# A change to a kernel

A Trainium2 kernel in raw Bass. Each change is traced through the code before it is run; then its result is given, and at the end why.

## The inputs

From the reference program:

~~~python
D_MODEL = 1024
BATCH = 1
SEQ = 512
DEPTH = 1
GLA_HEADS = 4
GLA_KEY_DIM = D_MODEL // 2
GLA_VALUE_DIM = D_MODEL
GLA_HEAD_K = GLA_KEY_DIM // GLA_HEADS
GLA_HEAD_V = GLA_VALUE_DIM // GLA_HEADS
GATE_RANK = 16
GATE_NORMALIZER = 16.0
CHUNK = 64
POOL_GROUPS = 4
POOL_WIDTH = D_MODEL // 2
POOL_GROUP_W = POOL_WIDTH // POOL_GROUPS
POOL_OUT_GROUP_W = D_MODEL // POOL_GROUPS
POOL_WINDOWS = (2, 4, 8, 16)
N_BRANCHES = 2
D_FF = -(-8 * D_MODEL // (3 * 256)) * 256
IN_WIDTH = 2 * GLA_KEY_DIM + 2 * GLA_VALUE_DIM + 2 * GATE_RANK + POOL_WIDTH + N_BRANCHES * D_MODEL
EPS = 1e-6
ATTN_HEADS = 8
ATTN_HEAD_DIM = 64
ATTN_WIDTH = ATTN_HEADS * ATTN_HEAD_DIM
DILATED_PATTERNS = ((128, 1), (512, 4), (2048, 16))
ATTN_BLOCK = 128
N_BUCKETS = 32
MAX_DISTANCE = 2048
NEG_INF = -1e30
HGRN_HEADS = 8
HGRN_KEY_DIM = 128
HGRN_VAL_DIM = 128
HGRN_FDIM = HGRN_HEADS * HGRN_KEY_DIM
HGRN_WIDTH = HGRN_HEADS * HGRN_VAL_DIM
HGRN_CHUNK = 64
_drawn_inputs = setup_inputs
def setup_inputs(seed=0):
    out = dict(first_inputs(seed))
    for name, value in second_inputs(seed + 1).items():
        if name != "x":
            out[name + "_2"] = value
    return out
def setup_inputs(seed=0):
    import zlib
    import numpy as np
    out = dict(_drawn_inputs(seed))
    spreads = {}
    factors = {'b_decay_fwd': 5.754,
     'b_decay_bwd': 5.541,
     'gla_norm': 3.584,
     'b_ada_2': 3.353,
     'norm_g_2': 2.896,
     'hgrn_onorm_g_2': 4.064,
     'hgrn_lb_2': 5.58}
    for name, (base, spread) in spreads.items():
        noise = np.random.default_rng([zlib.crc32(name.encode()), seed]).standard_normal(out[name].shape)
        drawn = base * np.exp(spread * noise) if base else spread * noise
        out[name] = __import__('jax').numpy.asarray(drawn.astype(out[name].dtype))
    for name, factor in factors.items():
        out[name] = (out[name] * factor).astype(out[name].dtype)
    return out
~~~

## The kernel

This version passes the check below. Parts that the changes do not touch are left out, as marked.

~~~python
import concourse.bass as bass
from concourse import mybir
from contextlib import ExitStack
import numpy as np
P = 128
DM = 1024
L = 512
KT = DM // P
TT = L // P
# ... lines 10 to 15 stand in the diff
D_FF = 2816
FT = D_FF // P
A_HEADS, AE = 8, 64
Q_ORDER = (3, 0, 2, 1)
AW = A_HEADS * AE
H_HEADS = 8
N_BUCKETS, MAX_DISTANCE = 32, 2048
# ... lines 23 to 28 left out
C_LR = 3072
C_U = C_LR + 2 * RANK
# ... lines 31 to 37 left out
U_LR, U_HEAD, U_C, U_POOL, U_BR, U_OUT = 0, 1, 17, 23, 24, 28
# ... lines 39 to 83 left out
def build(nc, inp, out):
# ... lines 85 to 89 left out
    def at(name, kb, shape, dt=f32):
        return nc.alloc_sbuf_tensor_at(name, shape, dt, offset=BASE + int(kb * KB))
    raw = at("raw", 0, [P, 2, 16 * P])
    whi = at("whi", 16, [P, 2, 16 * P], f32r)
    wlo = at("wlo", 32, [P, 2, 16 * P], f32r)
    hhi = at("hhi", 48, [P, KT, L], f32r)
    hlo = at("hlo", 64, [P, KT, L], f32r)
# ... lines 97 to 118 left out
    A0 = 101.5
    mid_col = small[:, 0:8]
    silu_c = small[:, 8:16]
    g2_col = small[:, 16:24]
    xnat = at("xnat", A0 + 16, [P, TT, DM])
    grow = at("grow", A0 + 33, [KT, P])
    vrow = at("vrow", A0 + 32, [P, P])
# ... lines 126 to 139 stand in the diff
    gr = at("gr", A0 + 54, [P, 2, L])
    qe, ke = at("qe", A0 + 58, [P, 2, L]), at("ke", A0 + 62, [P, 2, L])
    kd = at("kd", A0 + 66, [P, 2, L])
    ex = at("ex", A0 + 70, [P, 3, L])
    kdT = at("kdT", A0 + 76, [P, 2, TT, P])
    ga_sc = at("ga_sc", A0 + 80, [P, TT, P])
# ... lines 146 to 189 left out
    with ctx:
        acc = [ctx.enter_context(nc.psum_tensor(f"acc{b}", [P, L], f32)) for b in range(4)]
        M = [ctx.enter_context(nc.psum_tensor(f"mid{b}", [P, L], f32)) for b in range(4)]
        def sem(name):
            return ctx.enter_context(nc.semaphore(name))
        s_acc_free = [sem(f"acc_free{b}") for b in range(4)]
        s_unit_in = [sem(f"unit_in{b}") for b in range(2)]
        s_ada_in = [sem(f"ada_in{b}") for b in range(2)]
        s_a_out = sem("a_out")
        s_a_tr = sem("a_tr")
        s_acc_full = sem("acc_full")
# ... lines 201 to 222 left out
        s_apv = sem("apv")
# ... lines 224 to 234 left out
        s_der = sem("der")
# ... lines 236 to 242 left out
        s_gfin = sem("gfin")
# ... lines 244 to 264 left out
        s_h_out = sem("h_out")
        s_h_rs = sem("h_rs")
# ... lines 267 to 277 left out
        s_kd_tr = sem("kd_tr")
        s_kv = sem("kv")
        s_la = sem("la")
        s_la_abs = sem("la_abs")
        s_la_exp = sem("la_exp")
        s_la_ln = sem("la_ln")
# ... lines 284 to 289 stand in the diff
        s_merge_hi = sem("merge_hi")
        s_merge_lo = sem("merge_lo")
        s_merged = sem("merged")
        s_mod = sem("mod")
        s_n_hi = sem("n_hi")
        s_n_lo = sem("n_lo")
# ... lines 296 to 298 left out
        s_norm_lo = sem("norm_lo")
# ... lines 300 to 323 left out
        s_unit_hi = sem("unit_hi")
        s_unit_lo = sem("unit_lo")
# ... lines 326 to 330 left out
        s_wup_in = sem("wup_in")
        s_xT = sem("xT")
        s_x_back = sem("x_back")
        s_x_in = [sem(f"x_in{t}") for t in range(TT)]
# ... lines 335 to 341 left out
        def later(n):
            return not isinstance(n, int) or n > 0
# ... lines 344 to 349 left out
        def cols(t, k):
            return t[:, ds(k, 1), :].rearrange("p a n -> p (a n)") if not isinstance(k, int) else t[:, k, :]
        def col(t, k):
            return t[:, ds(k, 1)] if not isinstance(k, int) else t[:, k:k + 1]
        def vtile(v):
            return v.rearrange("p (a b) -> p a b", b=P)
        def used_before(u, lin=None):
            if isinstance(u, int) and lin is None:
                return first_tile(u - 1) if u >= 2 else 0
            return lin
        def split_hi(act, u, slot, n=16 * P, lin=None):
            act.wait_ge(s_unit_in[slot], unit_count(u, slot))
            if later(used_before(u, lin)):
                act.wait_ge(s_acc_full, used_before(u, lin))
            nc.scalar.activation(whi[:, slot, 0:n], raw[:, slot, 0:n], ACT.Copy).then_inc(s_unit_hi, 1)
        def split_lo(pool, u, slot, n=16 * P):
            pool.wait_ge(s_unit_hi, u + 1)
# ... lines 367 to 373 stand in the diff
        def pe_tile(bank, slot, j, nk, ncol, xh, xl):
            for k in range(nk):
                h = whi[:, slot, k * ncol + j * P:k * ncol + (j + 1) * P]
                lo = wlo[:, slot, k * ncol + j * P:k * ncol + (j + 1) * P]
                nc.tensor.matmul(acc[bank][:, :], h, xh[:, k, :], start=(k == 0), stop=False)
                nc.tensor.matmul(acc[bank][:, :], h, xl[:, k, :], start=False, stop=False)
                last = nc.tensor.matmul(acc[bank][:, :], lo, xh[:, k, :], start=False, stop=(k == nk - 1))
            last.then_inc(s_acc_full, 1)
        def pe_part(bank, slot, j, k0, k1):
            for k in range(k0, k1):
                ws = slice(k * 2 * P + j * P, k * 2 * P + (j + 1) * P)
                nc.tensor.matmul(acc[bank][:, :], whi[:, slot, ws], hhi[:, k, :], start=(k == 0), stop=False)
                nc.tensor.matmul(acc[bank][:, :], whi[:, slot, ws], hlo[:, k, :], start=False, stop=False)
                last = nc.tensor.matmul(acc[bank][:, :], wlo[:, slot, ws], hhi[:, k, :], start=False,
                                        stop=(k == KT - 1))
            if k1 == KT:
                last.then_inc(s_acc_full, 1)
        def pe_values(bank, slot, pair, xh, xl):
            for t in (2 * pair, 2 * pair + 1):
                o = acc[bank][:, (t % 2) * DV:(t % 2 + 1) * DV]
                for k in range(KT):
                    h, lo = whi[:, slot, k * DV:(k + 1) * DV], wlo[:, slot, k * DV:(k + 1) * DV]
                    xs = slice(t * P, (t + 1) * P)
# ... lines 397 to 399 left out
            last.then_inc(s_acc_full, 1)
        def kview(w, c0, n):
            return w.rearrange("(k p) n -> p k n", p=P)[:, :, ds(c0, n)]
        def rawk(slot, nk, ncol, j0=0, n=None):
            return raw[:, slot, 0:nk * ncol].rearrange("p (k n) -> p k n", k=nk)[:, :, j0:j0 + (n or ncol)]
        def TL(u0, c, per=0, i=0):
            t = first_tile(u0) + c
            if isinstance(i, int):
                t += per * i
                return t % 4, t + 1, t // 4
            return t % 4, t + 1 + i * per, t // 4 + i * (per // 4)
        def moved(u0, c, per=0, i=0):
            b, _, free = TL(u0, c, per, i)
            return s_acc_free[b], free + 1
        w_in, w_in2 = inp["w_in"][0], inp["w_in_2"][0]
        w_fin, w_fout = inp["w_ffn_in"][0], inp["w_ffn_out"][0]
# ... lines 416 to 422 left out
        def row_load(eng, name, r):
            v = inp[name]
# ... lines 425 to 429 left out
        def _(sp):
            def load(u, slot, src, nk=KT, ncol=2 * P):
                raw_free(sp, u)
                sp.dma_start(rawk(slot, nk, ncol), src).then_inc(s_unit_in[slot], 32)
            def load_pair(u, slot, w, ca, cb):
                raw_free(sp, u)
                sp.dma_start(rawk(slot, KT, 2 * P, 0, P), kview(w, ca, P)).then_inc(s_unit_in[slot], 16)
                sp.dma_start(rawk(slot, KT, 2 * P, P, P), kview(w, cb, P)).then_inc(s_unit_in[slot], 16)
            xn = inp["x"][0].rearrange("(t p) d -> t p d", p=P)
# ... lines 439 to 445 stand in the diff
            def head_loads(h, u):
                load_pair(u, 1, w_in, C_Q + h * DK, C_K + h * DK)
                load(u + 1, 0, kview(w_in, C_GA + h * 256, 256))
                load(u + 2, 1, kview(w_in, C_V + h * DV, 256))
                load(u + 3, 0, kview(w_in, C_R + h * DV, 256))
            head_loads(0, 1)
            with sp.Fori(1, GLA_HEADS) as h:
                head_loads(h, h * 4 + 1)
            for j in range(2):
                load(U_C + j, (U_C + j) % 2, kview(w_in, C_U + j * 256, 256))
            for j in range(4):
                load(U_C + 2 + j, (U_C + j) % 2, kview(w_in, C_GB + j * 256, 256))
            load(U_POOL, U_POOL % 2, inp["w_pool_group"][0].rearrange("g p n -> p g n"), nk=NG)
            for j in range(4):
                load(U_BR + j, j % 2, kview(inp["w_branch_gla"][0], j * 256, 256))
            sp.wait_ge(s_o_lo, KT)
            for t in range(TT):
                sp.dma_start(xnat[:, t, :], xn[t]).then_inc(s_x_back, 16)
            for j in range(4):
                load(U_OUT + j, j % 2, kview(inp["w_out"][0], j * 256, 256))
            def ada_load(n, slot):
                if later(n - 1):
                    sp.wait_ge(s_ada_used, n - 1)
                sp.dma_start(ada[:, slot, :, :], kview(inp["w_ada_2"][0], n * P, P)).then_inc(s_ada_in[slot], 16)
            for j in range(2):
                load_pair(U_FIN + j, j, w_fin, j * P, j * P + D_FF)
            sp.wait_ge(*moved(U_OUT, KT - 1))
            for j in range(2):
                ada_load(j, j)
            with sp.Fori(1, FT // 2) as i:
# ... lines 476 to 478 left out
            def ffn_out_load(i, j):
                u, half = U_FOUT + j + i * 4, FT // 2
                raw_free(sp, u)
                src = w_fout[(j % 2) * half * P:(j % 2 + 1) * half * P, :]
                sp.dma_start(rawk(j % 2, half, P), kview(src, i * 256 + (j // 2) * P, P))\
                    .then_inc(s_unit_in[j % 2], 32)
# ... lines 485 to 497 left out
            sp.wait_ge(s_norm_lo, nth(2) + KT)
            sp.wait_ge(s_bias_out, 16)
# ... lines 500 to 513 left out
            for t in (0, 2, 1, 3):
                if t < 2:
                    sp.wait_ge(s_y_dve, t + 1)
                else:
                    sp.wait_ge(s_y_act, t - 1)
                sp.dma_start(out[0, t * P:(t + 1) * P, :], ynat[:, t, :]).then_inc(s_y_out, 16)
            sp.wait_ge(s_y_out, 16 * TT)
        @block.scalar
        def _(act):
            A = nc.scalar.activation
            LN_EXP = "natural_log_exp_and_others"
            act.dma_start(grow[:, :], inp["norm_mix"][0].rearrange("(r p) -> r p", p=P)).then_inc(s_gain_in, 16)
# ... lines 526 to 529 left out
            def norm_rs(n):
# ... lines 531 to 534 left out
                A(nrs[:, :], nrs[:, :], ACT.Exp, scale=-0.5).then_inc(s_norm_rs, 1)
            def norm_hi(n, split, shift=False):
                for k in range(KT):
# ... lines 538 to 540 left out
                    if shift:
                        A(hhi[:, k, :], nht[:, k % 2, :], ACT.Identity, bias=mod[:, k:k + 1])\
                            .then_inc(s_norm_hi, 1)
                    else:
                        A(hhi[:, k, :], nht[:, k % 2, :], ACT.Copy).then_inc(s_norm_hi, 1)
            nc.scalar.preload_act_table_set(LN_EXP)
            act.wait_ge(s_eps, 1)
            for t in range(TT):
                act.wait_ge(s_x_in[t], 16)
# ... lines 550 to 552 left out
                  accum_out=xss[:, t:t + 1]).then_inc(s_x_rms, 1)
                act.wait_ge(s_x_rms, 3 * t + 1)
                A(xrs[:, t:t + 1], xss[:, t:t + 1], ACT.Ln, bias=eps_col[:, :], scale=1.0 / DM).then_inc(s_x_rms, 1)
                act.wait_ge(s_x_rms, 3 * t + 2)
                A(xrs[:, t:t + 1], xrs[:, t:t + 1], ACT.Exp, scale=-0.5).then_inc(s_x_rms, 1)
                if t == 0:
# ... lines 559 to 565 stand in the diff
                    .then_inc(s_norm_hi, 1)
# ... lines 567 to 573 stand in the diff
            A(brow[:, 0:L], M[3][0:A_HEADS, :], ACT.Copy).then_inc(s_bias_row, 1)
            A(brow[:, L:BW], M[2][0:A_HEADS, 0:BW - L], ACT.Copy).then_inc(s_bias_row, 1)
# ... lines 576 to 583 stand in the diff
                    act.wait_ge(s_la, i - 1)
                t = lt[:, 0, i % 2, :]
                A(t, M[i % 4][:, :], ACT.Abs, bias=vcol[:, R_BF + i:R_BF + i + 1]).then_inc(s_la_abs, 1)
                act.wait_ge(s_la_abs, i + 1)
                A(t, t, ACT.Exp, scale=-1.0).then_inc(s_la_exp, 1)
                act.wait_ge(s_la_exp, i + 1)
                A(t, t, ACT.Ln, bias=1.0).then_inc(s_la_ln, 1)
            act.wait_ge(s_bias_row, 2)
            act.dma_start(bias_dram, brow[:, :]).then_inc(s_bias_out, 16)
# ... lines 593 to 605 stand in the diff
                    act.wait_ge(s_acc_full, full)
                    A(cols(sig_ga, h * 2 + c), acc[b][:, :], ACT.Sigmoid).then_inc(s_acc_free[b], 1)
            def head_evict_v(h):
                for c in range(2):
                    b, full, _ = TL(U_HEAD, 4 + c, 8, h)
                    act.wait_ge(s_acc_full, full)
                    act.wait_ge(s_bias_out, 16)
                    A(gv[:, 2 * c:2 * c + 2, :].rearrange("p t v -> p (t v)"), acc[b][:, :], ACT.Copy)\
                        .then_inc(s_acc_free[b], 1)
            def head_evict_r(h):
                for c in range(2):
                    b, full, _ = TL(U_HEAD, 6 + c, 8, h)
                    act.wait_ge(s_acc_full, full)
                    if later(h):
                        act.wait_ge(s_gfin, h * 2 + 1)
                    A(gr[:, c, :], acc[b][:, :], ACT.Sigmoid).then_inc(s_r_sig, 1)
            def derive(h):
                for d in range(2):
# ... lines 624 to 626 left out
                    if later(h * 6 + 3 * d):
                        act.wait_ge(s_der, h * 6 + 3 * d)
                    A(ex[:, 0, :], b, ACT.Exp, scale=1.0 / 16).then_inc(s_gex, 1)
                    A(ex[:, 1, :], b, ACT.Exp, scale=-1.0 / 16).then_inc(s_gex, 1)
                    A(dec[:, d, :], last, ACT.Exp, scale=1.0 / 16).then_inc(s_gdec, 1)
                    act.wait_ge(s_gdf, h * 2 + d + 1)
                    A(ex[:, 2, :], ex[:, 2, :], ACT.Exp, scale=1.0 / 16).then_inc(s_gex, 1)
            def gla_kdT(g):
                for d in range(2):
                    act.wait_ge(s_kd_tr, g * 2 + d + 1)
                    A(kdT[:, d, :, :].rearrange("p t k -> p (t k)"), M[d][:, :], ACT.Copy).then_inc(s_kdT, 1)
# ... lines 638 to 641 left out
            def gla_rs(g):
                nc.scalar.preload_act_table_set(LN_EXP)
                act.wait_ge(s_gsum, g + 1)
                A(ex[:, 2, :], M[2][:, :], ACT.Ln, bias=eps_col[:, :]).then_inc(s_gln, 1)
                act.wait_ge(s_gln, g + 1)
                A(ex[:, 2, :], ex[:, 2, :], ACT.Exp, scale=-0.5).then_inc(s_grs, 1)
# ... lines 648 to 654 stand in the diff
            head_split(0, 3)
            head_evict_r(0)
            derive(0)
            with act.Fori(1, GLA_HEADS) as h:
                g = h - 1
                head_split(h, 0)
                head_evict_qk(h)
# ... lines 662 to 672 left out
            for j in range(2):
                split_hi(act, U_C + j + 1, (U_C + j + 1) % 2)
                for c in range(2):
                    b, full, _ = TL(U_C, 2 * j + c)
                    act.wait_ge(s_acc_full, full)
                    act.wait_ge(s_upad_zero, 1)
                    A(upad[:, 2 * j + c, PAD:PAD + L], acc[b][:, :], ACT.Copy).then_inc(s_acc_free[b], 1)
                if j == 0:
                    gla_kdT(g)
            for j in range(4):
                split_hi(act, U_C + 3 + j, (U_C + 3 + j) % 2, 4 * 2 * P if j == 3 else 16 * P)
# ... lines 684 to 687 left out
                if j == 2:
                    for m in range(NG):
                        act.wait_ge(s_gfin, 2 * GLA_HEADS + 1)
                        act.wait_ge(s_pooled, m + 1)
                        A(phi[:, m, :], upad[:, m, PAD:PAD + L], ACT.Copy).then_inc(s_p_hi, 1)
                for c in range(2):
                    b, full, _ = TL(U_C, 4 + 2 * j + c)
                    act.wait_ge(s_acc_full, full)
                    act.wait_ge(s_der, 6 * GLA_HEADS)
                    A(gbm[:, 2 * j + c, :], acc[b][:, :], ACT.Sigmoid).then_inc(s_acc_free[b], 1)
            split_hi(act, U_BR, U_BR % 2)
            act.wait_ge(s_acc_full, first_tile(U_POOL))
            for k in range(KT):
                act.wait_ge(s_gfin, 2 * GLA_HEADS + 1)
                A(hhi[:, k, :], o_all[:, k, :], ACT.Copy).then_inc(s_o_hi, 1)
            for j in range(4):
                split_hi(act, U_BR + j + 1, (U_BR + j + 1) % 2)
                for c in range(2):
                    k = 2 * j + c
                    act.wait_ge(s_merged, k + 1)
                    A(mhi[:, k, :], sig_ga[:, k, :], ACT.Copy).then_inc(s_merge_hi, 1)
            act.wait_ge(s_merge_lo, KT)
            for j in range(4):
                for k in (2 * j, 2 * j + 1):
                    act.wait_ge(s_x_tr, k + 1)
                    A(xres[:, k, :], M[k % 4][:, :], ACT.Copy).then_inc(s_x_res, 1)
# ... lines 714 to 720 left out
            def ffn_tile(i, j):
                b, full, _ = TL(U_FIN, 2 * j, 4, i)
                act.wait_ge(s_acc_full, full)
                A(fsg[:, j, :], acc[b][:, :], ACT.Sigmoid).then_inc(s_f_sig, 1)
                bu, _, free = TL(U_FIN, 2 * j + 1, 4, i)
                act.wait_ge(s_acc_free[bu], free + 1)
                A(cols(ahi, i * 2 + j), faa[:, j, :], ACT.Copy).then_inc(s_f_hi, 1)
# ... lines 728 to 736 left out
            with act.Fori(0, 4) as i:
                for j in range(4):
                    v = U_FOUT + 1 + j
                    split_hi(act, v + i * 4, v % 2, FT // 2 * P if j < 3 else 16 * P, lin=first_tile(v - 1) + i * 4)
                    if j % 2:
# ... lines 742 to 746 left out
                        A(fsg[:, 1, :], cols(xres, k), ACT.Square, scale=col(vcol, k + R_NFIN)).then_inc(s_mid_sq, 1)
# ... lines 748 to 755 left out
            A(nsq[:, 1, :], nsq[:, 1, :], ACT.Exp, scale=-0.5).then_inc(s_mid_step, 1)
# ... lines 757 to 759 left out
            def att_copy(i, c, dst, scale=1.0):
                b, full, _ = TL(U_ATT, c, 4, i)
                act.wait_ge(s_acc_full, full)
                A(dst[:, :], acc[b][:, :], ACT.Copy, scale=scale).then_inc(s_acc_free[b], 1)
# ... lines 764 to 768 left out
            def att_evict1(i):
# ... lines 770 to 772 left out
                b, full, _ = TL(U_ATT, 3, 4, i)
                act.wait_ge(s_acc_full, full)
                if later(i):
                    act.wait_ge(s_a_out, i + 1)
                A(az[:, :], acc[b][:, :], ACT.Sigmoid).then_inc(s_az_sig, 1)
            def att_vt(g):
                act.wait_ge(s_av_tr, g + 1)
                A(avt[:, :, :].rearrange("p t v -> p (t v)"), M[1][:, :], ACT.Copy).then_inc(s_avt, 1)
# ... lines 781 to 787 left out
            def att_pt(g):
                if later(g):
                    act.wait_ge(s_apv, g + 1)
# ... lines 791 to 818 left out
            def hg_evict_f(h):
                b, full, _ = TL(U_HG, 1, 4, h)
                act.wait_ge(s_acc_full, full)
                if later(h):
                    act.wait_ge(s_h_b, h)
                A(hf[:, :], acc[b][:, :], ACT.Sigmoid).then_inc(s_acc_free[b], 1)
            def hg_evict_q(h):
                b, full, _ = TL(U_HG, 0, 4, h)
                act.wait_ge(s_acc_full, full)
# ... lines 828 to 832 left out
            def hg_evict_i(g):
                b, full, _ = TL(U_HG, 2, 4, g)
                act.wait_ge(s_acc_full, full)
                if not later(g):
                    act.wait_ge(s_av_tr, A_HEADS // 2)
                A(hi_[:, :], acc[b][:, :], ACT.Copy).then_inc(s_acc_free[b], 1)
            def hg_evict_z(g):
                b, full, _ = TL(U_HG, 3, 4, g)
                act.wait_ge(s_acc_full, full)
                if later(g):
                    act.wait_ge(s_h_out, g + 1)
                else:
                    act.wait_ge(s_a_out, A_HEADS // 2 + 1)
# ... lines 846 to 862 left out
            def hg_copies(g):
                act.wait_ge(s_h_itr, g + 1)
                A(hit[:, :, :].rearrange("p t v -> p (t v)"), M[0][:, :], ACT.Copy).then_inc(s_h_cp, 1)
                act.wait_ge(s_h_ktr, g + 1)
                A(hkT[:, :, :].rearrange("p t k -> p (t k)"), M[1][:, :], ACT.Copy).then_inc(s_h_cp, 1)
# ... lines 868 to 870 left out
            def hg_rs(g):
# ... lines 872 to 874 left out
                A(hrs[:, :], hrs[:, :], ACT.Exp, scale=-0.5).then_inc(s_h_rs, 1)
# ... lines 876 to 882 left out
            def gate_evict(k):
                b, full, _ = TL(U_G2, k)
                act.wait_ge(s_acc_full, full)
                A((sga if k < KT else sgb)[:, k % KT, :], acc[b][:, :], ACT.Sigmoid).then_inc(s_acc_free[b], 1)
# ... lines 887 to 916 left out
            for j in range(2, 8):
                split_hi(act, U_G2 + j + 1, (j + 1) % 2)
# ... lines 919 to 922 left out
                if j == 5:
                    act.wait_ge(s_h_out, H_HEADS + 1)
                    for k in range(AW // P):
                        A(oahi[:, k, :], oa[:, k, :], ACT.Copy).then_inc(s_oa_hi, 1)
            for k in range(KT):
                A(hhi[:, k, :], ob[:, k, :], ACT.Copy).then_inc(s_ob_hi, 1)
            for u in range(U_BA, U_OUT2):
                split_hi(act, u + 1, (u + 1) % 2)
                if u >= U_BB:
                    for c in range(2):
                        k = 2 * (u - U_BB) + c
                        act.wait_ge(s_merge2, k + 1)
                        A(nhi[:, k, :], sgb[:, k, :], ACT.Copy).then_inc(s_n_hi, 1)
            def out_tile(k):
                act.wait_ge(*moved(U_OUT2, k))
                norm_square(2, k)
                A(yT[:, k, :], xres[:, k, :], ACT.Copy, scale=vcol[:, R_FG + k:R_FG + k + 1]).then_inc(s_yT, 1)
            for u in range(U_OUT2, U_END - 1):
                split_hi(act, u + 1, (u + 1) % 2)
# ... lines 942 to 949 left out
            A(xrs, xss, ACT.Exp, scale=-0.5).then_inc(s_norm_rs, 1)
            act.wait_ge(s_norm_rs, 3)
            act.wait_ge(s_y_nat, KT)
            for t in (2, 3):
                A(ynat[:, t, :], ynat[:, t, :], ACT.Copy, scale=xrs[:, t:t + 1]).then_inc(s_y_act, 1)
        @block.vector
        def _(dve):
# ... lines 957 to 963 stand in the diff
            V.memset(one_col[:, :], 1.0).then_inc(s_means, 1)
            for t, width in ((mean_dm, DM), (mean_dv, DV), (mean_p, P)):
                V.memset(t[:, :], 1.0 / width).then_inc(s_means, 1)
            V.memset(rst[:, :], 1.0).then_inc(s_rst, 1)
            dve.wait_ge(s_rst, 1)
            V.memset(rst[:, :].rearrange("p (n c) -> p n c", c=CHUNK)[:, :, 0], 0.0).then_inc(s_rst, 1)
# ... lines 970 to 978 left out
            def norm_split(n, g, rs=nrs, shift=False):
                def low(k):
                    dve.wait_ge(s_norm_hi, nth(n + 1) + k + 1)
                    h = hhi[:, k, :].bitcast(f32)
                    if shift:
                        V.scalar_tensor_tensor(hlo[:, k, :], nht[:, k % 2, :], mod[:, k:k + 1], h, ALU.add,
                                               ALU.subtract).then_inc(s_norm_lo, 1)
                    else:
                        V.tensor_tensor(hlo[:, k, :], nht[:, k % 2, :], h, ALU.subtract).then_inc(s_norm_lo, 1)
                for k in range(KT):
                    if k > 1:
                        dve.wait_ge(s_norm_lo, nth(n + 1) + k - 1)
# ... lines 991 to 999 left out
            for k in range(KT):
                dve.wait_ge(s_norm_hi, k + 1)
                V.scalar_tensor_tensor(hlo[:, k, :], x_bank(k)[:, :], vcol[:, R_NM + k:R_NM + k + 1],
                                       hhi[:, k, :].bitcast(f32), ALU.mult, ALU.subtract).then_inc(s_norm_lo, 1)
# ... lines 1004 to 1032 left out
            def gla_derive(h):
                dve.wait_ge(*moved(U_HEAD, 0, 8, h))
                dve.wait_ge(*moved(U_HEAD, 1, 8, h))
                dve.wait_ge(s_b_ready, 8)
                for d in range(2):
# ... lines 1038 to 1040 left out
                    if later(h * 6 + 3 * d):
                        dve.wait_ge(s_der, h * 6 + 3 * d)
# ... lines 1043 to 1045 left out
                    V.tensor_tensor(qe[:, d, :], gq[:, :], ex[:, 0, :], ALU.mult).then_inc(s_der, 1)
                    dve.wait_ge(s_gex, h * 6 + 3 * d + 2)
                    V.tensor_tensor(ke[:, d, :], gk[:, :], ex[:, 1, :], ALU.mult).then_inc(s_der, 1)
                    dve.wait_ge(s_gex, h * 6 + 3 * d + 3)
                    V.tensor_tensor(kd[:, d, :], gk[:, :], ex[:, 2, :], ALU.mult).then_inc(s_der, 1)
            def head_r(h):
                for c in range(2):
                    b, _, _ = TL(U_HEAD, 6 + c, 8, h)
                    dve.wait_ge(s_r_sig, h * 2 + c + 1)
                    V.tensor_tensor(gr[:, c, :], gr[:, c, :], acc[b][:, :], ALU.mult).then_inc(s_acc_free[b], 1)
# ... lines 1056 to 1081 left out
            def gla_final(g):
# ... lines 1083 to 1086 left out
                for j in range(2):
                    b, _, free = TL(U_HEAD, 6 + j, 8, g)
                    dve.wait_ge(s_gt, g * 2 + j + 1)
                    dve.wait_ge(s_acc_free[b], free + 1)
                    V.tensor_tensor(cols(o_all, g * 2 + j), ex[:, j, :], gr[:, j, :], ALU.mult)\
                        .then_inc(s_gfin, 1)
# ... lines 1093 to 1106 left out
            for m, w in enumerate(POOL_WINDOWS):
# ... lines 1108 to 1115 left out
                while step < w:
                    n -= step
                    dst = (ptmp, ptmp2)[flip][:, 0:n]
                    V.tensor_tensor(dst, src[:, 0:n], src[:, step:step + n], ALU.add).then_inc(s_pool_add, 1)
# ... lines 1120 to 1137 left out
            dve.wait_ge(s_gfin, 2 * GLA_HEADS + 1)
# ... lines 1139 to 1145 left out
            for k in range(KT):
                b, full, free = TL(U_POOL, k)
                dve.wait_ge(s_acc_full, full)
                dve.wait_ge(*moved(U_C, 4 + k))
                V.scalar_tensor_tensor(gbm[:, k, :], acc[b][:, :], vcol[:, R_PS + k:R_PS + k + 1], gbm[:, k, :],
                                       ALU.mult, ALU.mult).then_inc(s_acc_free[b], 1)
# ... lines 1152 to 1154 left out
            for k in range(KT):
                b, full, free = TL(U_BR, k)
                dve.wait_ge(s_acc_full, full)
                V.tensor_tensor(sig_ga[:, k, :], sig_ga[:, k, :], acc[b][:, :], ALU.mult)\
                    .then_inc(s_acc_free[b], 1)
                dve.wait_ge(s_acc_free[b], free + 1)
# ... lines 1161 to 1165 left out
            for k in range(KT):
                b, full, free = TL(U_OUT, k)
                dve.wait_ge(s_acc_full, full)
                dve.wait_ge(s_x_res, k + 1)
                V.tensor_tensor(xres[:, k, :], xres[:, k, :], acc[b][:, :], ALU.add).then_inc(s_acc_free[b], 1)
# ... lines 1171 to 1173 left out
            def ada_tile(n, slot):
                w = ada[:, slot, :, :]
                dve.wait_ge(s_ada_in[slot], (n - slot) * 8 + 16)
# ... lines 1177 to 1185 left out
            with dve.Fori(0, FT // 2) as i:
                for j in range(2):
                    ada_tile(i * 2 + j, j)
                    bg, _, gfree = TL(U_FIN, 2 * j, 4, i)
# ... lines 1190 to 1204 left out
            def ffn_out(i):
                for j in range(4):
                    b, full, _ = TL(U_FOUT, j, 4, i)
# ... lines 1208 to 1266 left out
            def att_out(g):
                dve.wait_ge(s_apv, g + 2)
                b, _, free = TL(U_ATT, 3, 4, g)
                dve.wait_ge(s_acc_free[b], free + 1)
                V.tensor_tensor(cols(oa, g), az[:, :], M[2][:, :], ALU.mult).then_inc(s_a_out, 1)
            def att_z(i):
                b, _, _ = TL(U_ATT, 3, 4, i)
                dve.wait_ge(s_az_sig, i + 1)
                V.tensor_tensor(az[:, :], az[:, :], acc[b][:, :], ALU.mult).then_inc(s_acc_free[b], 1)
# ... lines 1276 to 1287 left out
            def hg_gate(dst, sigmoid, c, h):
                b, _, _ = TL(U_HG, c, 4, h)
                dve.wait_ge(sigmoid, h + 1)
                V.tensor_tensor(dst[:, :], dst[:, :], acc[b][:, :], ALU.mult).then_inc(s_acc_free[b], 1)
# ... lines 1292 to 1359 left out
            def hg_final(g):
                dve.wait_ge(s_h_rs, g + 2)
# ... lines 1362 to 1364 left out
                b, _, free = TL(U_HG, 3, 4, g)
                dve.wait_ge(s_acc_free[b], free + 1)
                V.tensor_tensor(cols(ob, g), hsq[:, :], hz[:, :], ALU.mult).then_inc(s_h_out, 1)
# ... lines 1368 to 1387 left out
            for k in range(KT):
                dve.wait_ge(s_ob_hi, k + 1)
                V.tensor_tensor(hlo[:, k, :], ob[:, k, :], hhi[:, k, :].bitcast(f32), ALU.subtract)\
                    .then_inc(s_ob_lo, 1)
            for k in range(KT):
                b, full, _ = TL(U_BA, k)
                dve.wait_ge(s_acc_full, full)
                dve.wait_ge(*moved(U_G2, k))
                V.tensor_tensor(sga[:, k, :], sga[:, k, :], acc[b][:, :], ALU.mult).then_inc(s_acc_free[b], 1)
            for k in range(KT):
                b, full, free = TL(U_BB, k)
                dve.wait_ge(s_acc_full, full)
                dve.wait_ge(*moved(U_G2, KT + k))
                V.tensor_tensor(sgb[:, k, :], sgb[:, k, :], acc[b][:, :], ALU.mult).then_inc(s_acc_free[b], 1)
                dve.wait_ge(s_acc_free[b], free + 1)
# ... lines 1403 to 1413 left out
            for k in range(KT):
                for m in {4: (0, 1), 5: (2,), 6: (3,), 7: (4, 5)}.get(k, ()):
                    y_evict(m)
                b, full, _ = TL(U_OUT2, k)
                dve.wait_ge(s_acc_full, full)
                V.scalar_tensor_tensor(xres[:, k, :], acc[b][:, :], mod[:, 2 * KT + k:2 * KT + k + 1], xres[:, k, :],
                                       ALU.mult, ALU.add).then_inc(s_acc_free[b], 1)
# ... lines 1421 to 1426 left out
                V.tensor_scalar(ynat[:, t, :], ynat[:, t, :], xrs[:, t:t + 1], None, ALU.mult).then_inc(s_y_dve, 1)
        @block.gpsimd
        def _(pool):
            nc.gpsimd.memset(vrow[:, :], 0.0).then_inc(s_vrow_zero, 1)
            nc.gpsimd.memset(wup[:, :, :], 0.0).then_inc(s_vrow_zero, 1)
            nc.gpsimd.memset(relb[:, :], 1.0).then_inc(s_vrow_zero, 1)
# ... lines 1433 to 1445 stand in the diff
            nc.gpsimd.tensor_copy(masks[:, :, :], mask_src[:, :, :]).then_inc(s_masks, 1)
            with pool.Fori(1, (U_POOL - 1) // 2) as i:
                split_lo(pool, i * 2 + 1, 1)
                split_lo(pool, i * 2 + 2, 0)
            split_lo(pool, U_POOL, 1, 4 * 2 * P)
            for start, end, n in ((U_BR, U_FOUT, 16 * P), (U_FOUT, U_ATT, FT // 2 * P), (U_ATT, U_END, 16 * P)):
                with pool.Fori(0, (end - start) // 2) as i:
                    split_lo(pool, i * 2 + start, 0, n)
                    split_lo(pool, i * 2 + start + 1, 1, n)
        @block.tensor
        def _(pe):
            mm = nc.tensor.matmul
            def tile(u0, c, slot, j, per=0, i=0, nk=KT, ncol=2 * P, xh=hhi, xl=hlo):
                b, _, free = TL(u0, c, per, i)
                if later(free):
                    pe.wait_ge(s_acc_free[b], free)
                pe_tile(b, slot, j, nk, ncol, xh, xl)
            def unit_as_ready(u0, slot, ready, base, per=2, xh=hhi, xl=hlo, nk=KT):
                banks = []
                for j in range(per):
                    b, _, free = TL(u0, j)
                    pe.wait_ge(s_acc_free[b], free)
                    banks.append(b)
                for k in range(nk):
                    pe.wait_ge(ready, base + k + 1)
                    for j, b in enumerate(banks):
                        o, js = acc[b][:, :], slice((k * per + j) * P, (k * per + j + 1) * P)
                        mm(o, whi[:, slot, js], xh[:, k, :], start=(k == 0), stop=False)
                        mm(o, whi[:, slot, js], xl[:, k, :], start=False, stop=False)
                        last = mm(o, wlo[:, slot, js], xh[:, k, :], start=False, stop=(k == nk - 1))
                        if k == nk - 1:
                            last.then_inc(s_acc_full, 1)
            def units(u0, n, xh=hhi, xl=hlo, nk=KT, ncol=2 * P, ready=None, base=0):
                per = ncol // P
                for m in range(n):
                    pe.wait_ge(s_unit_lo, u0 + m + 1)
                    if m == 0 and ready is not None:
                        unit_as_ready(u0, u0 % 2, ready, base, per, xh, xl, nk)
                        continue
                    for j in range(per):
                        tile(u0, per * m + j, (u0 + m) % 2, j, nk=nk, ncol=ncol, xh=xh, xl=xl)
            def norm_mean(n):
                pe.wait_ge(s_means, 4)
                pe.wait_ge(s_norm_acc, nth(n) + KT)
                if n == 1:
                    pe.wait_ge(s_mid_step, 1)
                    mm(M[1][:, :], mean_dm[:, :], fsg[:, 0, :], start=True, stop=True).then_inc(s_mid_sum, 1)
                    mm(M[3][:, :], mean_dm[:, :], faa[:, 0, :], start=True, stop=True).then_inc(s_norm_sum, 1)
                else:
                    mm(M[3][:, :], mean_dm[:, :], nacc[:, :], start=True, stop=True).then_inc(s_norm_sum, 1)
# ... lines 1496 to 1498 left out
            for t in range(TT):
                pe.wait_ge(s_x_n, t + 1)
                for k in range(KT):
                    if t == 0 and k == 4:
                        pe.wait_ge(s_gain, 1)
                    last = nc.tensor.transpose(x_bank(k)[:, t * P:(t + 1) * P], xnat[:, t, k * P:(k + 1) * P],
# ... lines 1505 to 1518 stand in the diff
            pe.wait_ge(s_bias_src, 32)
            mm(M[3][0:A_HEADS, :], relb[0:N_BUCKETS + 1, :], hot[:, 0:L], start=True, stop=True)\
                .then_inc(s_bias_mm, 1)
# ... lines 1522 to 1528 stand in the diff
                if i == 4:
                    pe.wait_ge(s_unit_lo, U_HEAD + 1)
                    head_tiles(0, 0, 0)
                    head_tiles(0, 1, 1)
                if i == 1:
                    pe.wait_ge(s_vcol, 1)
# ... lines 1535 to 1538 left out
                mm(M[i % 4][:, :], wup[:, i // 4, (i % 4) * P:(i % 4 + 1) * P], lrT[:, :], start=True, stop=True)\
                    .then_inc(s_up_mm, 1)
            def gla_scores(g):
                for d in range(2):
                    pe.wait_ge(s_der, g * 6 + 3 * d + 3)
                    if d == 0:
                        pe.wait_ge(s_gfin, g * 2 + 1)
# ... lines 1546 to 1549 left out
                    for t in range(TT):
                        ts = slice(t * P, (t + 1) * P)
                        last = mm(M[2 + d][:, ts], ke[:, d, ts], qe[:, d, ts], start=True, stop=True)
                    last.then_inc(s_gsc, 1)
            def gla_kv(g):
                pe.wait_ge(s_kdT, g * 2 + 2)
                pe.wait_ge(s_gmask, g * 3 + 3)
                pe.wait_ge(*moved(U_HEAD, 4, 8, g))
                pe.wait_ge(*moved(U_HEAD, 5, 8, g))
                for s in range(NCH - 1):
                    for d in range(2):
                        n = s if d == 0 else NCH - 1 - s
                        rows = slice(n % 2 * CHUNK, (n % 2 + 1) * CHUNK)
                        if s >= 2:
                            pe.wait_ge(s_gst, g * 14 + 2 * (s - 2) + d + 1)
                        mm(M[2 * d + s % 2][:, 0:DV], kdT[rows, d, n // 2, :], gv[rows, n // 2, :],
                           start=True, stop=True).then_inc(s_kv, 1)
            def gla_out(g):
                pe.wait_ge(s_gst, g * 14 + 14)
                for j in range(2):
                    js = slice(j * P, (j + 1) * P)
                    for t in range(TT):
                        mm(M[j][:, t * P:(t + 1) * P], gv[:, t, js], ga_sc[:, t, :], start=(t == 0), stop=False,
                           skip_group_check=True)
# ... lines 1574 to 1576 left out
                    for n in range(NCH - 1):
                        last = mm(M[j][:, n * CHUNK:(n + 1) * CHUNK], st[:, 1, NCH - 2 - n, js],
                                  qe[:, 1, n * CHUNK:(n + 1) * CHUNK], start=False, stop=(n == NCH - 2),
                                  skip_group_check=True)
                    last.then_inc(s_go, 1)
            def gla_sum(g):
                pe.wait_ge(s_gsq_sum, g + 1)
                mm(M[2][:, :], mean_dv[:, :], ex[:, 0, :], start=True, stop=True).then_inc(s_gsum, 1)
            def head_values(h, c):
                b, _, free = TL(U_HEAD, 4 + c, 8, h)
                if later(free):
                    pe.wait_ge(s_acc_free[b], free)
                pe_values(b, 1, c, hhi, hlo)
            def head_iteration(h, gla):
                g = h - 1
                if gla:
                    pe.wait_ge(s_unit_lo, h * 4 + U_HEAD + 1)
# ... lines 1594 to 1596 left out
                pe.wait_ge(s_unit_lo, h * 4 + U_HEAD + 2)
# ... lines 1598 to 1601 left out
                pe.wait_ge(s_unit_lo, h * 4 + U_HEAD + 3)
# ... lines 1603 to 1606 left out
                pe.wait_ge(s_unit_lo, h * 4 + U_HEAD + 4)
# ... lines 1608 to 1617 left out
            pe.wait_ge(s_unit_lo, U_C + 1 + 1)
# ... lines 1619 to 1621 left out
            for m in range(2, 6):
                pe.wait_ge(s_unit_lo, U_C + m + 1)
# ... lines 1624 to 1629 left out
            pe.wait_ge(s_unit_lo, U_POOL + 1)
            for gr_ in range(NG):
                pe.wait_ge(s_p_lo, gr_ + 1)
                for j in range(2):
                    b, _, free = TL(U_POOL, 2 * gr_ + j)
                    if later(free):
                        pe.wait_ge(s_acc_free[b], free)
# ... lines 1637 to 1639 left out
                    mm(acc[b][:, :], wlo[:, 1, ws], phi[:, gr_, :], start=False, stop=True)\
                        .then_inc(s_acc_full, 1)
            units(U_BR, 4, ready=s_o_lo)
            pe.wait_ge(s_x_back, 16 * TT)
            pe.wait_ge(s_gfin, 2 * GLA_HEADS + 1)
# ... lines 1645 to 1653 left out
            def ada_tile(n, slot):
                pe.wait_ge(s_ada_sum, n + 1)
                mm(M[2][:, ds(n, 1)], ada[:, slot, 0, :], one_col[:, :], start=True, stop=True,
                   skip_group_check=True).then_inc(s_ada_used, 1)
            norm_mean(0)
            def gate_up(i, j):
                pe.wait_ge(s_unit_lo, i * 2 + U_FIN + j + 1)
# ... lines 1661 to 1669 left out
            def ffn_out(i, j):
                half = FT // 2
                ks = slice(j % 2 * half, (j % 2 + 1) * half)
                pe.wait_ge(s_unit_lo, i * 4 + U_FOUT + j + 1)
# ... lines 1674 to 1684 left out
            def tile_part(c, slot, j, i, k0, k1):
                b, _, free = TL(U_ATT, c, 4, i)
                if k0 == 0:
                    pe.wait_ge(s_acc_free[b], free)
                pe_part(b, slot, j, k0, k1)
            def att_scores(g, first, end):
# ... lines 1691 to 1693 left out
                for m in range(first, end):
                    q = Q_ORDER[m]
                    for a in range(2):
                        b, c0 = score_bank(q, a)
                        r = slice(a * AE, (a + 1) * AE)
                        if q == 0 and a == 0:
                            pe.wait_ge(s_a_out, g + 1)
# ... lines 1701 to 1724 left out
            def att_pv(g):
# ... lines 1726 to 1732 left out
                last.then_inc(s_apv, 1)
            def att_iteration(i):
                g = i - 1
                pe.wait_ge(s_unit_lo, i * 2 + U_ATT + 1)
# ... lines 1737 to 1793 left out
            def hg_out(g):
# ... lines 1795 to 1797 left out
                for t in range(TT):
                    mm(M[2][:, t * P:(t + 1) * P], hit[:, t, :], hsc[:, t, :], start=(t == 0), stop=False,
                       skip_group_check=True)
# ... lines 1801 to 1857 left out
            for t in range(TT):
                last = mm(M[3][:, t:t + 1], nacc[:, t * P:(t + 1) * P], mean_dm[:, 0:1], start=True, stop=True,
                          skip_group_check=True)
# ... lines 1861 to 1880 left out
~~~

## The check

Each version is built for the chip and then run in the instruction-level simulator with its race detector on. The run must end, and the outputs must be finite and agree with the reference within bounds. A version can fail by a data race, a semaphore race, a deadlock, NaN or inf, wrong values, a read of memory that it has not written, or a refusal by the build. The simulator fills memory that was never written with NaN and refuses most reads of bytes that still belong to an earlier tile.

## Change 1, to the kernel above

~~~diff
--- before.py
+++ after.py
@@ -10,6 +10,7 @@
 GLA_HEADS, DK, DV, CHUNK = 4, 128, 256, 64
 NCH = L // CHUNK
 RANK = 16
+LR = 2 * RANK
 POOL_WINDOWS = (2, 4, 8, 16)
 NG = len(POOL_WINDOWS)
 PAD = 8
@@ -126,14 +127,15 @@
     hot = at("hot", A0 + 34, [N_BUCKETS + 1, BW])
     brow = at("brow", A0 + 37, [A_HEADS, BW])
     mask_src = at("mask_src", A0 + 88, [P, LEVELS + 3, P])
-    wup = at("wup", A0 + 40, [2 * RANK, 2, L])
+    wup = at("wup", A0 + 40, [P, 2, L])
     nsq = at("nsq", A0, [P, 2, L])
     nacc = at("nacc", A0 + 4, [P, L])
     nrs = at("nrs", A0 + 6, [P, L])
     nht = at("nht", A0 + 8, [P, 2, L])
     b_all = at("b_all", A0, [P, 8, L])
     o_all = at("o_all", A0 + 16, [P, KT, L])
-    lrT = at("lrT", A0 + 44, [2 * RANK, L])
+    wlr = at("wlr", A0 + 58, [P, KT, LR])
+    lrT = at("lrT", A0 + 44, [P, L])
     gq, gk = at("gq", A0 + 32, [P, L]), at("gk", A0 + 34, [P, L])
     lt = at("lt", A0 + 46, [P, 2, 2, L])
     gv = at("gv", A0 + 36, [P, TT, DV])
@@ -284,6 +286,7 @@
         s_la_min = sem("la_min")
         s_lb = sem("lb")
         s_logit = sem("logit")
+        s_lr_in = sem("lr_in")
         s_mask_src = sem("mask_src")
         s_masks = sem("masks")
         s_merge2 = sem("merge2")
@@ -367,7 +370,7 @@
             nc.gpsimd.tensor_tensor(wlo[:, slot, 0:n], raw[:, slot, 0:n], whi[:, slot, 0:n].bitcast(f32),
                                     ALU.subtract).then_inc(s_unit_lo, 1)
         def unit_count(u, slot):
-            return 32 * (u // 2 + 1) if isinstance(u, int) else (u - slot) * 16 + 32
+            return 32 * (u // 2 + slot) if isinstance(u, int) else (u - slot) * 16 + 32 * slot
         def raw_free(sp, u):
             if later(u - 1):
                 sp.wait_ge(s_unit_lo, u - 1)
@@ -439,7 +442,7 @@
             sp.dma_start(ident[:, :], inp["ident"]).then_inc(s_id_in, 16)
             for t in range(TT):
                 sp.dma_start(xnat[:, t, :], xn[t]).then_inc(s_x_in[t], 16)
-            load(0, 0, kview(w_in, C_LR, P), ncol=P)
+            sp.dma_start(wlr[:, :, :], kview(w_in, C_LR, LR)).then_inc(s_lr_in, 16)
             sp.wait_ge(s_vrow_zero, 3)
             for name, r in ROWS:
                 row_load(sp, name, r)
@@ -559,7 +562,6 @@
                     act.wait_ge(s_gain_mm, 1)
                     A(vcol[:, R_NM:R_NM + KT], M[0][:, 0:KT], ACT.Copy).then_inc(s_gain, 1)
             act.wait_ge(s_gain, 1)
-            split_hi(act, 0, 0, KT * P)
             for k in range(KT):
                 act.wait_ge(s_xT, k + 1)
                 A(hhi[:, k, :], x_bank(k)[:, :], ACT.Identity, scale=vcol[:, R_NM + k:R_NM + k + 1])\
@@ -567,7 +569,7 @@
             split_hi(act, 1, 1)
             b, full, _ = TL(U_LR, 0)
             act.wait_ge(s_acc_full, full)
-            A(lrT[:, :], acc[b][0:2 * RANK, :], ACT.Copy).then_inc(s_acc_free[b], 1)
+            A(lrT[:, :], acc[b][:, :], ACT.Copy).then_inc(s_acc_free[b], 1)
             act.wait_ge(s_vcol_mm, 1)
             A(vcol[:, KT:P], M[1][:, KT:P], ACT.Copy).then_inc(s_vcol, 1)
             act.wait_ge(s_bias_mm, 2)
@@ -576,8 +578,16 @@
             split_hi(act, 2, 0)
             nc.scalar.preload_act_table_set(LN_EXP)
             act.wait_ge(s_vcol, 1)
+            def head_evict_qk(h):
+                for c, dst, sc in ((0, gq, DK ** -0.5), (1, gk, 1.0)):
+                    b, full, _ = TL(U_HEAD, c, 8, h)
+                    act.wait_ge(s_acc_full, full)
+                    if later(h):
+                        act.wait_ge(s_der, h * 6)
+                    A(dst[:, :], acc[b][:, :], ACT.Copy, scale=sc).then_inc(s_acc_free[b], 1)
             for i in range(8):
                 if i == 6:
+                    head_evict_qk(0)
                     split_hi(act, 3, 1)
                 act.wait_ge(s_up_mm, i + 1)
                 if i > 1:
@@ -593,13 +603,6 @@
             act.wait_ge(s_lb, 3)
             A(lbt[:, 3:5, :], lbt[:, 3:5, :], ACT.Exp).then_inc(s_lb, 1)
             A(small[:, 24:32], vcol[:, R_C:R_C + KT], ACT.Sigmoid).then_inc(s_csig, 1)
-            def head_evict_qk(h):
-                for c, dst, sc in ((0, gq, DK ** -0.5), (1, gk, 1.0)):
-                    b, full, _ = TL(U_HEAD, c, 8, h)
-                    act.wait_ge(s_acc_full, full)
-                    if later(h):
-                        act.wait_ge(s_der, h * 6)
-                    A(dst[:, :], acc[b][:, :], ACT.Copy, scale=sc).then_inc(s_acc_free[b], 1)
             def head_evict_ga(h):
                 for c in range(2):
                     b, full, _ = TL(U_HEAD, 2 + c, 8, h)
@@ -648,7 +651,6 @@
             def head_split(h, j):
                 v = U_HEAD + 1 + j
                 split_hi(act, v + h * 4, v % 2, lin=first_tile(v - 1) + h * 8)
-            head_evict_qk(0)
             head_evict_ga(0)
             head_split(0, 2)
             head_evict_v(0)
@@ -957,7 +959,7 @@
             V = nc.vector
             def hold(a=0):
                 V.memset(tick[:, a * 6:a * 6 + 1], 0.0)
-            for n, started in enumerate((s_gfin, s_a_out, s_apv, s_h_out, s_h_rs)):
+            for n, started in enumerate((s_gfin, s_a_out, s_apv, s_h_out, s_h_rs, s_unit_hi, s_unit_lo)):
                 V.memset(tick[:, n + 1:n + 2], 0.0).then_inc(started, 1)
             V.memset(eps_col[:, :], EPS).then_inc(s_eps, 1)
             V.memset(eps2_col[:, :], EPS * EPS).then_inc(s_eps, 1)
@@ -1433,13 +1435,14 @@
             pool.wait_ge(s_vrow_zero, 3)
             pool.dma_start(relb[0:N_BUCKETS, :], inp["rel_bias_2"]).then_inc(s_bias_src, 16)
             pool.dma_start(hot[:, :], inp["hot"]).then_inc(s_bias_src, 16)
+            for c in range(P // LR):
+                pool.dma_start(wup[c * LR:c * LR + RANK, 0, :], inp["w_decay_up_fwd"][0]).then_inc(s_wup_in, 16)
+                pool.dma_start(wup[c * LR + RANK:(c + 1) * LR, 1, :], inp["w_decay_up_bwd"][0]).then_inc(s_wup_in, 16)
+            pool.wait_ge(s_x_in[TT - 1], 16)
             pool.dma_start(mask_src[:, :, :], inp["masks"]).then_inc(s_mask_src, 16)
             e = inp["edge"]
             pool.dma_start(edge[:, :, :].rearrange("p g c -> p (g c)"),
                           bass.AP(tensor=e.tensor, offset=0, ap=[[0, P], [1, NG * 2 * PAD]])).then_inc(s_edge_in, 16)
-            pool.dma_start(wup[0:RANK, 0, :], inp["w_decay_up_fwd"][0]).then_inc(s_wup_in, 16)
-            pool.dma_start(wup[RANK:2 * RANK, 1, :], inp["w_decay_up_bwd"][0]).then_inc(s_wup_in, 16)
-            split_lo(pool, 0, 0, KT * P)
             split_lo(pool, 1, 1)
             split_lo(pool, 2, 0)
             pool.wait_ge(s_mask_src, 16)
@@ -1505,14 +1508,16 @@
                                                ident[:, :])
                     if t == TT - 1:
                         last.then_inc(s_xT, 1)
-            pe.wait_ge(s_unit_lo, 0 + 1)
+            pe.wait_ge(s_lr_in, 16)
             b, _, _ = TL(U_LR, 0)
-            for k in range(KT):
-                pe.wait_ge(s_norm_lo, k + 1)
-                ks = slice(k * P, (k + 1) * P)
-                mm(acc[b][:, :], whi[:, 0, ks], hhi[:, k, :], start=(k == 0), stop=False)
-                mm(acc[b][:, :], whi[:, 0, ks], hlo[:, k, :], start=False, stop=False)
-                last = mm(acc[b][:, :], wlo[:, 0, ks], hhi[:, k, :], start=False, stop=(k == KT - 1))
+            strips = P // LR
+            for m in range(KT // strips):
+                pe.wait_ge(s_norm_lo, (m + 1) * strips)
+                for h in (hhi, hlo):
+                    for c in range(strips):
+                        k = m * strips + c
+                        last = mm(acc[b][c * LR:(c + 1) * LR, :], wlr[:, k, :], h[:, k, :].bitcast(f32),
+                                  start=(m == 0 and h is hhi), stop=(m == 1 and h is hlo), skip_group_check=True)
             last.then_inc(s_acc_full, 1)
             pe.wait_ge(s_rows_in, 12 * 16)
             nc.tensor.transpose(M[1][:, 0:P], vrow[:, :], ident[:, :]).then_inc(s_vcol_mm, 1)
@@ -1522,7 +1527,7 @@
             mm(M[2][0:A_HEADS, 0:BW - L], relb[0:N_BUCKETS + 1, :], hot[:, L:BW], start=True, stop=True)\
                 .then_inc(s_bias_mm, 1)
             pe.wait_ge(*moved(U_LR, 0))
-            pe.wait_ge(s_wup_in, 32)
+            pe.wait_ge(s_wup_in, 2 * (P // LR) * 16)
             def head_tiles(h, c, j):
                 tile(U_HEAD, c, (1 + c // 2) % 2, j, 8, h)
             for i in range(8):
~~~

### Trace

1. Hunks in order.
 - `LR = 32`.
 - `wup` grows to [P, 2, L] and `lrT` to [P, L]. A new f32 `wlr` [P, 8, 32] sits at A0+58.
 - New semaphore `s_lr_in`.
 - `unit_count` is rewritten.
 - SP replaces the load of unit 0 with a DMA into `wlr`.
 - ACT loses `split_hi(act, 0, 0, KT * P)`, and the eviction to `lrT` covers 128 partitions.
 - `head_evict_qk(0)` moves into the `i == 6` trip of the decay loop.
 - DVE adds `s_unit_hi` and `s_unit_lo` to the seeding loop, which touches `tick` columns 6 and 7.
 - Pool issues eight `wup` DMAs, then waits on `s_x_in[TT - 1]` before the mask DMA. It loses `split_lo(0)`.
 - PE computes the low-rank tile in four column strips of `acc[0]` and waits for 128 on `s_wup_in`.

2. Arithmetic of the low-rank product. `strips` = 4 and m runs 0, 1.
 - At m=0, k = 0..3 go to partitions 0-31, 32-63, 64-95 and 96-127. At m=1, k = 4..7 go to the same strips.
 - Strip c therefore holds the partial for k=c and k=c+4, with both `hhi` and `hlo` multiplied by the full fp32 `wlr`.
 - `wup` plane 0 holds the forward matrix in rows 32c..32c+15. Plane 1 holds the backward one in rows 32c+16..32c+31. Other rows are zero from the memset.
 - Contracting 128 partitions of `wup` with `lrT` adds the four partials, and the 16 foreign rows of each strip meet zeros. The value is the same as before.

3. Do the `start` flags clobber neighbouring strips? `start=(m == 0 and h is hhi)` is true once per strip. The Trainium skill's PSUM page says the first matmul of a group clears bits over the bank times the quadrants it writes. Each strip is exactly one 32-partition quadrant, so c=1 does not touch c=0. Then m=0 `hlo` and both m=1 passes accumulate. `stop` is set on m=1 `hlo` for each strip, and the increment rides on the final one (c=3). Output starts 0/32/64/96 are the legal column tiles. Both operands are fp32: `wlr` natively, `h` by `.bitcast(f32)`. M=32, K=128 and N=512 fit one bank.

4. Is `acc[0]` still being read as an `x_bank` when strip 0 starts?
 - The old code wrote `acc[0]` after `s_norm_lo >= 1`; the new code waits for `(m + 1) * strips` = 4, which is later.
 - `s_norm_lo` k comes from the DVE instruction that reads `x_bank(k)`, itself behind ACT's `hhi` write.
 - The definition of `x_bank` is left out, but the wait is strictly stronger.
 - At m=1 the wait is 8, covering k=4..7 and the later transpose into `M[1]`.

5. Memory of `wlr`. It takes 8*32*4 = 1024 bytes at A0+58..59 and overlays only `qe` among printed names: `lt` ends at A0+54 and `gr` at A0+58. It is filled by one DMA of +16, and PE waits for 16. `qe` is first written by `gla_derive(0)` on DVE, after `moved(U_HEAD, 0, 8, 0)`. That increment comes from ACT after `s_acc_full >= 2`, and PE's tile 1 follows the low-rank tile in order. The reuse is ordered.

6. `wup` and `lrT` readiness. The memset covers the enlarged `wup` and `s_vrow_zero >= 3` is awaited by Pool before its DMAs. Eight DMAs add 128, and PE waits for `2 * 4 * 16` = 128, so no partial count passes. `wup` spans A0+40..44, `lrT` A0+44..46, the same columns as before. All 128 partitions of `acc[0]` have been written, so the wider eviction reads no unwritten bytes.

7. Unit counts after removing unit 0.
 - u=1, slot 1: 32*(0+1) = 32, two DMAs of 16.
 - u=2, slot 0: 32*(1+0) = 32, the first load in that slot.
 - u=3, slot 1: 64. u=4, slot 0: 64.
 - U_POOL=23, slot 1: 32*12 = 384, twelve odd units 1..23.
 - Register form: u=5, slot 1 gives 64+32 = 96; u=6, slot 0 gives 96, for units 2, 4, 6. These agree.

8. `s_unit_hi` and `s_unit_lo` now start with one DVE increment. Can a wait be met by a different increment?
 - SP's load of unit 2 waits `s_unit_lo >= 1`. Candidates are DVE's seed and Pool's `split_lo(1)`.
 - Pool waits `s_unit_hi >= 2`, needing both the seed and ACT's `split_hi(1)`.
 - ACT reaches that only after `act.wait_ge(s_eps, 1)`, and DVE increments `s_eps` after both seeds in its strict FIFO.
 - So the seed precedes Pool's increment through DVE, `s_eps`, ACT, `s_unit_hi`, Pool. Value 1 is always the seed.
 - Value 2 is unit 1, as PE's `s_unit_lo, U_HEAD + 1` expects. Unit 2 lands in slot 0 of `raw`, which nothing used before, so releasing it early is safe.

9. `tick` columns. `hold(1)` would write column 6, so at least seven columns are implied; n=6 writes column 7. The allocation is left out, so its width cannot be confirmed. Column 6 shared with `hold` is written by DVE only and its value is not used in a printed line.

10. `head_evict_qk(0)` moved earlier. It writes `gq` at A0+32..34 and `gk` at A0+34..36, over `vrow`, `grow` and `hot`.
 - ACT already waited `s_gain_mm`, `s_vcol_mm` and `s_bias_mm >= 2`, so PE's reads of all three have completed.
 - `brow` starts at A0+37 and is untouched, and its DMA may remain in flight.
 - `Copy` is a filler present in every table set.

11. Does the early eviction deadlock? It waits `s_acc_full` 2 and 3. PE produces those at its `i == 4`, before the fifth up-projection, behind `s_unit_lo >= 2`. ACT has already passed `s_up_mm >= 6` at i=5, so the tiles have been issued. `split_hi(3)` next waits for `first_tile(2)` = 3, the same tiles. Banks 1 and 2 need no earlier free count, since t//4 = 0.

12. Pool's new wait on `s_x_in[3]`: SP issues the x loads before its own `s_vrow_zero` wait, so no cycle arises. The mask load still precedes `pool.wait_ge(s_mask_src, 16)`.

13. DVE's `gla_derive(0)` may see `moved(U_HEAD, ...)` earlier, but it still waits `s_b_ready >= 8`, and `b_ready` depends on all eight decay tiles. Its writes to `qe`, `ke` and `kd` do not overlap `brow` or `lt`.

14. The forecast is a pass. The riskiest new access is the seeded `s_unit_lo`, closed by `act.wait_ge(s_eps, 1)` behind the DVE seeds. Residual doubt lies in the unprinted width of `tick` and in left-out buffers that may share A0+58.

Verdict before the run: it passes the check (chance of passing: 82 in 100).

### Result

The version passed the check. It also gave the right result on a Trainium2 chip.

## Why change 1 passed

A near version failed with a semaphore race:

~~~text
SemaphoreRace: PE (I-3582) waits for semaphore $104 unit_in0 >= 32, which can be met by SP (I-158) (incremented it to 32) and also by SP (I-175) (incremented it to 64): on hardware the wait may pass after either.
~~~

From that version to this one:

~~~diff
--- before.py
+++ after.py
@@ -287,4 +287,5 @@
         s_lb = sem("lb")
         s_logit = sem("logit")
+        s_lr_in = sem("lr_in")
         s_mask_src = sem("mask_src")
         s_masks = sem("masks")
@@ -370,5 +371,5 @@
                                     ALU.subtract).then_inc(s_unit_lo, 1)
         def unit_count(u, slot):
-            return 32 * (u // 2 + 1) if isinstance(u, int) else (u - slot) * 16 + 32
+            return 32 * (u // 2 + slot) if isinstance(u, int) else (u - slot) * 16 + 32 * slot
         def raw_free(sp, u):
             if later(u - 1):
@@ -442,5 +443,5 @@
             for t in range(TT):
                 sp.dma_start(xnat[:, t, :], xn[t]).then_inc(s_x_in[t], 16)
-            sp.dma_start(wlr[:, :, :], kview(w_in, C_LR, LR)).then_inc(s_unit_in[0], 32)
+            sp.dma_start(wlr[:, :, :], kview(w_in, C_LR, LR)).then_inc(s_lr_in, 16)
             sp.wait_ge(s_vrow_zero, 3)
             for name, r in ROWS:
@@ -1508,5 +1509,5 @@
                     if t == TT - 1:
                         last.then_inc(s_xT, 1)
-            pe.wait_ge(s_unit_in[0], 32)
+            pe.wait_ge(s_lr_in, 16)
             b, _, _ = TL(U_LR, 0)
             strips = P // LR
~~~

The easiest place to break was the wait for the low-rank weights. This change moves them out of the unit pipeline: `wlr` is loaded directly, and DVE seeds `s_unit_hi` and `s_unit_lo`. The seed alone meets `raw_free(sp, 2)`, that is `s_unit_lo >= 1`, so SP may load unit 2 into slot 0 with nothing from PE ordering it.

In the near version the `wlr` load added 32 to `s_unit_in[0]`, PE waited for 32, and the unit 2 load took the same semaphore to 64. The message names these: PE's wait on `unit_in0 >= 32` can be met by SP I-158 or I-175. I-175 is likely the unit 2 load.

Here `s_lr_in` has one printed increment, the `wlr` DMA's 16, and PE waits for exactly 16. `s_unit_in[0]` then starts with unit 2, so `unit_count` gives 32 there.

In the earlier passing kernel, `s_unit_lo >= 1` came from `split_lo(pool, 0, 0, KT * P)`, behind `split_hi(act, 0, 0, KT * P)`, whose wait consumed the 32 first.

The rule behind the message: an increment that a wait did not count must be ordered after the wait or after the increments that the wait counted. The Trainium skill's DMA page gives the hardware ground: two DMAs in flight on one semaphore can fill the count before the first has landed. The near version on a chip: not run.

The trace in hindsight. The forecast was right. Step 5 decided it: "filled by one DMA of +16, and PE waits for 16" is the private semaphore that the near version lacked. Step 7's counts recompute to 32, 32, 64, 64, 384, 96 and 96; step 8 correctly orders the seeds through `s_eps`. Step 10 has one slip, which does no harm: ACT issues the DMA of `brow` after the decay loop, so at `i == 6` it is not yet in flight. Step 8 noted that unit 2 is released early but asked only about `raw`, not about a wait on `s_unit_in[0]`; step 14 named `s_unit_lo` as riskiest.

Steps 4, 9 and 11 rested partly on the left-out `x_bank`, `tick` allocation and `first_tile`. The pass settles, for the simulator, the doubts about the width of `tick` and about overlap at A0+58. The chip result was also right.

To carry over. When a DMA leaves a pipeline and a seed replaces the stage that held back the next load, check that no wait on the moved DMA shares a semaphore with that now earlier load, unless the wait is for the total of both or the load is ordered after that wait or after the moved DMA's increments, and recount the slot totals.
